# A change to a kernel

A Trainium2 kernel in raw Bass. Each change is traced through the code before it is run; then its result is given, and at the end why.

## The inputs

From the reference program:

~~~python
D_MODEL = 1024
BATCH = 1
SEQ = 256
DEPTH = 2
N_BRANCH = 4
MIX_W = D_MODEL // N_BRANCH
HEAD_DIM = 64
CONV_A_K = 31
NA_HEADS = MIX_W // HEAD_DIM
NA_ROWS = 8
NA_COLS = 16
GRID_W = 64
DIL_HEADS = MIX_W // HEAD_DIM
DIL_PAIRS = ((128, 1), (512, 4), (2048, 16))
SWA_Q_HEADS = MIX_W // HEAD_DIM
SWA_KV_HEADS = SWA_Q_HEADS // 2
SWA_WINDOW = 128
Q_BLOCK = 128
ROPE_THETA = 500000.0
ROPE_DIMS = HEAD_DIM // 4
D_FF = 2816
FFN_CONV_K = 3
EPS = 1e-6
NEG_INF = -1e30
IN_SIZES = (
    N_BRANCH * D_MODEL,
    2 * MIX_W,
    3 * NA_HEADS * HEAD_DIM,
    3 * DIL_HEADS * HEAD_DIM,
    SWA_Q_HEADS * HEAD_DIM,
    2 * SWA_KV_HEADS * HEAD_DIM,
)
N_IN = sum(IN_SIZES)
IN_SPLITS = [int(s) for s in np.cumsum(IN_SIZES)[:-1]]
DEPTH_2 = 1
CHUNK = 128
SSD_INNER = D_MODEL
SSD_HEADDIM = 64
SSD_HEADS = SSD_INNER // SSD_HEADDIM
SSD_GROUPS = 2
SSD_STATE = 128
SSD_CONV = 4
SSD_CONV_DIM = SSD_INNER + 2 * SSD_GROUPS * SSD_STATE
LRU_WIDTH = D_MODEL
LRU_BLOCKS = 4
def setup_inputs(seed=0):
    out = dict(first_inputs(seed))
    for name, value in second_inputs(seed + 1).items():
        if name != "x":
            out[name + "_2"] = value
    return out
def setup_inputs(seed=0):
    import zlib
    import numpy as np
    out = dict(_drawn_inputs(seed))
    spreads = {}
    factors = {'g_mix': 3.23,
     'gate_b': 8.0,
     'a_conv_b': 4.246,
     'a_ln_g': 3.628,
     'a_ln_b': 8.0,
     'na_qn': 8.0,
     'na_kn': 8.0,
     'na_rpb': 3.077,
     'dil_qn': 8.0,
     'dil_kn': 8.0,
     'swa_qn': 8.0,
     'swa_kn': 8.0,
     'swa_sink': 8.0,
     'ffn_conv_b': 4.457,
     'norm_mix_2': 3.556,
     'ssd_conv_b_2': 5.661,
     'ssd_norm_2': 29.068,
     'lru_conv_b_2': 8.386,
     'lru_b_a_2': 35.22,
     'lru_b_i_2': 50.322,
     'norm_ffn_2': 14.743,
     'ffn_conv_b_2': 21.062,
     'norm_final_2': 23.243,
     'ssd_d_2': 64.0}
    for name, (base, spread) in spreads.items():
        noise = np.random.default_rng([zlib.crc32(name.encode()), seed]).standard_normal(out[name].shape)
        drawn = base * np.exp(spread * noise) if base else spread * noise
        out[name] = __import__('jax').numpy.asarray(drawn.astype(out[name].dtype))
    for name, factor in factors.items():
        out[name] = (out[name] * factor).astype(out[name].dtype)
    return out
~~~

## The kernel

This version passes the check below. Parts that the changes do not touch are left out, as marked.

~~~python
from contextlib import ExitStack, contextmanager
import numpy as np
import concourse.bass as bass
from concourse import mybir
F32 = mybir.dt.float32
F32R = mybir.dt.float32r
ALU = mybir.AluOpType
ACT = mybir.ActivationFunctionType
AX = mybir.AxisListType.X
P = 128
T = 256
D = 1024
CH = D // P
# ... lines 14 to 16 left out
RING = 4
# ... lines 18 to 48 left out
    at, out = 0, {}
# ... lines 50 to 76 left out
        self.n, self.loops, self.n_loops, self.last = {}, [], 0, None
# ... lines 78 to 84 left out
    def skip(self, sem, k=1, role="wait"):
        self.n[(sem.name, role)] = self.n.get((sem.name, role), 0) + k * STEP.get(sem.name, 1)
    def next(self, sem, k=1, role="wait"):
        self.skip(sem, k, role)
        return self.value(sem, role)
    def inc(self, sem, k=1):
        self.skip(sem, k, "made")
        self.last = sem
        return k * STEP.get(sem.name, 1)
# ... lines 94 to 99 left out
        before = dict(self.n)
# ... lines 101 to 108 left out
def program(nc, t, per_trip, found, blocks=3):
    with ExitStack() as ctx:
# ... lines 111 to 117 left out
        w_hi = [sb(f"w_hi{s}", D, F32R) for s in range(RING)]
        w_lo = [sb(f"w_lo{s}", D, F32R) for s in range(RING)]
        both = sb("both", 2 * CH * T, F32R)
        h_hi, h_lo = (both, 0), (both, 1)
# ... lines 122 to 132 left out
        A2R, _ = columns([("v", 2 * D), ("y", CH * T), ("p", 2 * W15)])
# ... lines 134 to 136 left out
        pre = sb("pre", 4 * T)
# ... lines 138 to 142 left out
        def a2(name, lo, n, parts=P, table=A2):
            lo = lo + table[name]
            return arena[0:parts, lo:lo + n] if isinstance(lo, int) else arena[0:parts, bass.ds(lo, n)]
# ... lines 146 to 173 left out
        def gain_rows(at, n=1):
# ... lines 175 to 177 left out
        def bank(b, lo=0, n=512):
            return psum[:, b * 512 + lo:b * 512 + lo + n]
        def tok(buf, half, lo=0, n=D):
            return buf[:, half * D + lo:half * D + lo + n]
        def slot(s):
            return bank(4 + s, 0, T)
# ... lines 184 to 188 left out
        def low_part(k):
            return bank(4 + k, T, T), a1("sc", k * T, T)
# ... lines 191 to 201 left out
        def chunk(buf, c, n=1):
            if isinstance(buf, tuple):
                return part_of(buf, c, 0, T)
            return buf[:, c * T:(c + n) * T] if isinstance(c, int) else buf[:, bass.ds(c * T, n * T)]
        raw_full = [signal(f"raw_full{s}", 16) for s in range(RING)]
        hi_ready, lo_ready = signal("hi_ready"), signal("lo_ready")
        unit_done = signal("unit_done")
        slot_free = signal("slot_free")
        act_free = signal("act_free")
# ... lines 211 to 222 left out
        low_out, sum_ready, inverse_ready = signal("low_out"), signal("sum_ready"), signal("inverse_ready")
        root_rows, factors, rows_ready = signal("root_rows"), signal("factors"), signal("rows_ready")
        sd_ready, rest_ready, hf_ready = signal("sd_ready"), signal("rest_ready"), signal("hf_ready")
        hhi_ready, hlo_ready = signal("hhi_ready"), signal("hlo_ready")
# ... lines 227 to 260 left out
        def _(sp):
# ... lines 262 to 267 left out
            def load_group(at, u, s):
# ... lines 269 to 275 left out
                unit = t["units"][at + first:at + first + step * (n - 1) + 1:step, :, lo:lo + D // n].rearrange("u p c -> p u c")
                sp.dma_start(raw[s][:, :].rearrange("p (u c) -> p u c", u=n), unit).then_inc(raw_full[s], d.inc(raw_full[s]))
            def load_four(first, step, part, s):
                sp.wait_ge(hi_ready, d.next(hi_ready))
                sp.wait_ge(lo_ready, d.next(lo_ready))
                unit = t["units"][first:first + 3 * step + 1:step, :, part * T:(part + 1) * T].rearrange("u p c -> p u c")
# ... lines 282 to 289 left out
            def load(index, s):
                sp.wait_ge(hi_ready, d.next(hi_ready))
                sp.wait_ge(lo_ready, d.next(lo_ready))
                unit = t["units"][index] if isinstance(index, int) else t["units"][bass.ds(index, 1)].rearrange("a p c -> p (a c)")
# ... lines 294 to 331 left out
            def load_columns(first, k, s):
# ... lines 333 to 335 left out
                unit = t["units"][at:at + 7:2, :, lo:lo + T].rearrange("u p c -> p u c")
# ... lines 337 to 353 left out
        def _(pool):
# ... lines 355 to 367 left out
        def _(act):
# ... lines 369 to 374 left out
            def high(n=1):
                for _ in range(n):
                    loads = 1 if d.loops else loads_of(d.n.get((hi_ready.name, "made"), 0))
                    if not d.loops and d.n.get((hi_ready.name, "made"), 0) >= total_units:
                        return
                    s = units_hi[0] % RING
                    units_hi[0] += 1
                    act.wait_ge(raw_full[s], d.next(raw_full[s], loads))
                    act.wait_ge(unit_done, d.next(unit_done, 1, "slot"))
                    act.activation(w_hi[s][:, :], raw[s][:, :], ACT.Copy).then_inc(hi_ready, d.inc(hi_ready))
# ... lines 385 to 498 left out
            for layer in range(DEPTH):
# ... lines 500 to 517 left out
                for k in range(2):
                    high()
                    act.wait_ge(unit_done, d.next(unit_done))
                    act.activation(a1("sg", k * T, T), slot(2 + k), ACT.Sigmoid).then_inc(sg_ready, d.inc(sg_ready))
                act.activation(small[:, 57:58], small[:, 60:61], ACT.Sqrt)
                def spread_gains():
                    act.wait_ge(gain_out, d.next(gain_out))
                    if layer == 0:
                        act.wait_ge(consts1_full, 16)
                        act.wait_ge(gain_out, d.next(gain_out))
                        act.activation(ck("hstat", 0, 4 * ROPE), bank(2, 6 * HD, 4 * ROPE), ACT.Copy).then_inc(act_own, d.inc(act_own))
# ... lines 529 to 542 left out
                def queries(g):
# ... lines 544 to 551 left out
                    last.then_inc(act_free, d.inc(act_free, 2))
                def turned_tiles(b, j, n):
                    act.wait_ge(qt_ready, d.next(qt_ready))
                    act.activation(a1("qk", j * T, n * T), bank(b, 0, n * T), ACT.Copy).then_inc(qk_ready, d.inc(qk_ready))
# ... lines 556 to 574 left out
                last.then_inc(act_free, d.inc(act_free, 2))
# ... lines 576 to 586 left out
                for p in range(len(PIECES)):
# ... lines 588 to 593 left out
                    if p == LN_AT + 2:
                        act.wait_ge(var_ready, d.next(var_ready))
                        act.activation(rows[:, :], bank(3, 0, T), ACT.Copy).then_inc(var_out, d.inc(var_out))
# ... lines 597 to 610 left out
                    else:
# ... lines 612 to 616 left out
                        act.activation(chunk(y_hi, 0, 2), a1("sg", 0, 2 * T), ACT.Copy).then_inc(yhi_ready, d.inc(yhi_ready))
# ... lines 618 to 648 left out
                def middle(j, b, k):
                    act.wait_ge(sum_ready, d.next(sum_ready))
# ... lines 651 to 702 left out
            def next_slot():
                slots[0] += 1
                return (slots[0] - 1) % RING
            def take():
# ... lines 707 to 714 stand in the diff
            def parts_high(buf, c, src, n=1):
                act.activation(chunk(y_hi, buf * CH + c, n), src, ACT.Copy).then_inc(yhi2_ready, d.inc(yhi2_ready))
# ... lines 717 to 720 left out
            act.activation(p2("b_a", 0, 2 * CH), p2("b_a", 0, 2 * CH), ACT.Copy, scale=0.5).then_inc(act_own, d.inc(act_own))
# ... lines 722 to 733 left out
            act.activation(small[0:HEADS, 58:59], small[0:HEADS, 58:59], ACT.Copy, scale=-1.0).then_inc(act_own, d.inc(act_own))
            def xbc_silu(c):
                act.wait_ge(conv_done, d.next(conv_done))
                act.activation(a2("xbc", c * T, T), a2("xbc", c * T, T), ACT.Silu).then_inc(silu_ready, d.inc(silu_ready))
# ... lines 738 to 755 left out
            for k, factor in enumerate((-4.0, 4.0)):
                act.activation(small[:, 24 + CH * k:32 + CH * k], small[:, 16:24], ACT.Copy, scale=factor).then_inc(act_own, d.inc(act_own))
# ... lines 758 to 767 left out
            for b in range(4):
                for k in range(4):
# ... lines 770 to 773 left out
                    name, bias, c = (("r", "b_a"), ("i", "b_i"))[k // 2] + (2 * b + k % 2,)
                    act.activation(a2(name, c * T, T), slot(next_slot()), ACT.Tanh, scale=0.5, bias=p2(bias, c))\
# ... lines 776 to 792 stand in the diff
                if q < 2:
                    for k in (2 * q, 2 * q + 1):
# ... lines 795 to 799 left out
            def gate_rows(first=False):
# ... lines 801 to 803 left out
                for half in range(2):
                    act.activation(pre[:, half * 512:(half + 1) * 512], bank(4 + next_slot()), ACT.Sigmoid).then_inc(act_out, d.inc(act_out))
            def branch_passes():
                d.skip(unit_done, 4)
# ... lines 808 to 814 stand in the diff
            for g in range(2):
                high(4)
# ... lines 817 to 819 left out
            for h in range(HEADS):
                act.wait_ge(seg_ready, d.next(seg_ready))
                act.activation(seg(h), seg(h), ACT.Exp).then_inc(dec_ready, d.inc(dec_ready))
                if h % 2 == 0:
                    high()
                    d.skip(unit_done)
                    next_slot()
                elif 3 <= h < 11:
                    act.wait_ge(yh_ready, d.next(yh_ready))
                    load_segments((h + 5) // 2)
            d.skip(yh_ready, CH - 4)
            for c in range(CH):
                act.activation(chunk(pre, (c + 2) % RING), slot(take()), ACT.Silu).then_inc(act_free, d.inc(act_free))
                if c:
                    act.wait_ge(prod_ready, d.next(prod_ready))
                    act.activation(a2("seg", (c - 1) % 4 * T, T), a2("xbc", (c - 1) * T, T), ACT.Square)\
                        .then_inc(sq_ready, d.inc(sq_ready))
            act.wait_ge(prod_ready, d.next(prod_ready))
            act.activation(a2("seg", (CH - 1) % 4 * T, T), a2("xbc", (CH - 1) * T, T), ACT.Square)\
                .then_inc(sq_ready, d.inc(sq_ready))
            def head_square(h):
                act.wait_ge(ryf_ready, d.next(ryf_ready))
# ... lines 842 to 848 stand in the diff
                    head_square(h - 2)
                gate_high(2 * h + 1)
# ... lines 851 to 854 left out
                if h in (1, 2):
                    for q in (2 * h - 2, 2 * h - 1):
                        act.wait_ge(hf_ready, d.next(hf_ready))
                        act.activation(chunk(y_hi, CH + 2 * q, 2), a2("xbc", 2 * q * T, 2 * T), ACT.Copy)\
                            .then_inc(yhi2_ready, d.inc(yhi2_ready))
            head_square(RET_H - 2)
            def head_high(y):
                act.wait_ge(prod_ready, d.next(prod_ready))
                act.activation(chunk(y_hi, y), ar("y", y * T, T), ACT.Copy).then_inc(yhi2_ready, d.inc(yhi2_ready))
# ... lines 864 to 882 left out
            def merged_highs(first):
                pair = next_slot(), next_slot()
                act.wait_ge(mt_ready, d.next(mt_ready))
                for c in range(first, first + 4):
                    if c - first >= 2:
                        act.wait_ge(mlo_ready, d.next(mlo_ready))
                    act.activation(chunk(y_hi, CH + c), merged_turned(pair, c), ACT.Copy).then_inc(mhi_ready, d.inc(mhi_ready))
# ... lines 890 to 912 left out
            def middle(j, b, s):
                act.wait_ge(sum_ready, d.next(sum_ready))
# ... lines 915 to 962 left out
        def _(pe):
            d = Desk(pe, "pe", per_trip, found)
            n_units, n_slots = [0], [0]
            def next_slot():
                s = n_slots[0] % RING
                n_slots[0] += 1
                return s
# ... lines 970 to 973 left out
            def blocks_of(w, k):
                return w[:, k * P:(k + 1) * P]
            def unit():
                s = n_units[0] % RING
                n_units[0] += 1
                pe.wait_ge(lo_ready, d.next(lo_ready))
                return s
            def linear_unit(src_hi, src_lo, first=None, free=slot_free):
                s = unit()
                o = slot(next_slot())
                if free is not None:
                    pe.wait_ge(free, d.next(free))
                for c in range(CH):
                    if first is not None:
                        pe.wait_ge(first, d.next(first))
# ... lines 989 to 998 stand in the diff
                    last = pe.matmul(slot(k), blocks_of(w_lo[s], c), chunk(h_hi, c), start=False, stop=(c == CH - 1), skip_group_check=True)
                last.then_inc(unit_done, d.inc(unit_done))
            pair = []
            def value_part(part):
                s = unit()
                if part == 0:
                    pe.wait_ge(slot_free, d.next(slot_free, 2))
                    pair[:] = [next_slot(), next_slot()]
# ... lines 1007 to 1032 left out
            def last_two(hi, lo, c, ready):
                s = unit()
# ... lines 1035 to 1037 left out
                other = unit()
                pe.wait_ge(ready, d.next(ready))
                token_rows(other, hi, lo, c + 1, 0, True)
# ... lines 1041 to 1046 stand in the diff
                        pe.matmul(bank(7, 0, T), zero[:, 0:P], zero[:, :], start=True, stop=True)
            def turn_norm():
                pe.wait_ge(slot_free, d.value(slot_free, "wait", -RING))
# ... lines 1050 to 1063 left out
                        at = A1["qk"] + TILE_AT[q_tile] * T + r * P
                        ak = A1["qk"] + TILE_AT[k_tile] * T
# ... lines 1066 to 1088 left out
            def last_two_turning(hi, lo, c, ready):
# ... lines 1090 to 1102 left out
                pe.wait_ge(slot_free, d.value(slot_free, "wait", -RING))
# ... lines 1104 to 1109 left out
            def feed_forward(n):
                pair = []
                for _ in range(2):
                    pair.append((unit(), next_slot()))
                    pe.wait_ge(slot_free, d.next(slot_free))
                for c in range(CH):
                    pe.wait_ge(hlo_ready, d.next(hlo_ready))
# ... lines 1117 to 1153 left out
            for layer in range(DEPTH):
# ... lines 1155 to 1158 left out
                def group_unit(g, part):
                    s = unit()
                    if part == 0:
                        free = slot_free if g < 2 else act_free
                        pe.wait_ge(free, d.next(free, 2))
# ... lines 1164 to 1179 left out
                def fill():
                    k, part = divmod(next(parts), 4)
                    s = unit()
                    if part == 0:
                        free = act_free if k < 2 else slot_free
                        pe.wait_ge(free, d.next(free, 2))
# ... lines 1186 to 1215 left out
                pe.wait_ge(act_free, d.value(act_free, "wait", -1))
# ... lines 1217 to 1260 left out
                def branch_unit(n):
                    s = unit()
                    pe.wait_ge(slot_free, d.next(slot_free, 2))
# ... lines 1264 to 1276 left out
                def turn_mixed(g):
                    pe.wait_ge(merged_ready, d.next(merged_ready))
                    pair = None
                    if g:
                        pe.wait_ge(slot_free, d.next(slot_free, 2))
# ... lines 1282 to 1299 left out
                next_slot(), next_slot()
                last_two_turning(y_hi, y_lo, 2 * CH - 2, mlo_ready)
# ... lines 1302 to 1310 stand in the diff
                        linear_unit(src_hi, src_lo)
            def turn_rows(at):
# ... lines 1313 to 1322 stand in the diff
                if c == 8:
                    pe.wait_ge(consts2_full, d.next(consts2_full))
# ... lines 1325 to 1333 left out
            for b in range(4):
                s = unit()
                for k in range(4):
                    o = slot(next_slot())
                    free = act_free if b and k < 3 else slot_free
                    pe.wait_ge(free, d.next(free))
                    for c in range(2):
                        last = mm3(o, blocks_of(w_hi[s], 2 * k + c), blocks_of(w_lo[s], 2 * k + c),
                                   chunk(y1_hi, 2 * b + c), chunk(y1_lo, 2 * b + c), c == 0, c == 1)
# ... lines 1343 to 1347 left out
                    pe.wait_ge(xdt_ready, d.next(xdt_ready))
                for c in range(2):
# ... lines 1350 to 1358 stand in the diff
                bt, ct = CH + g, CH + GROUPS + g
# ... lines 1360 to 1367 stand in the diff
                for half in range(2):
                    for c in range(2):
# ... lines 1370 to 1373 left out
            def gate_columns(free=slot_free, between=lambda part: None):
                pe.wait_ge(free, d.next(free, 2))
                pair = next_slot(), next_slot()
                for part in range(4):
                    column_part(lambda *at: part_of(h_hi, *at), lambda *at: part_of(h_lo, *at), part, pair)
                    between(part)
            def branch_columns(first, free=slot_free, between=lambda part: None):
                pe.wait_ge(free, d.next(free, 2))
                pair = next_slot(), next_slot()
                for part in range(4):
                    column_part(lambda c, lo, n: y_hi[:, (first + c) * T + lo:(first + c) * T + lo + n],
# ... lines 1385 to 1391 stand in the diff
            gate_columns()
            branch_columns(0)
            pe.wait_ge(cbm_ready, d.next(cbm_ready, GROUPS))
            def ssd_heads(k):
# ... lines 1396 to 1398 left out
                for h in (2 * k, 2 * k + 1):
                    lo = h % 2 * HD
                    pe.wait_ge(m_ready, d.next(m_ready))
                    pe.matmul(psum[lo:lo + HD, b * 512:b * 512 + T], a2("xdt", h * HD, HD), seg(h)[:, 0:T], start=True, stop=False)
                    last = pe.matmul(psum[lo:lo + HD, b * 512 + P:b * 512 + T], a2("xdt", D + h * HD, HD), seg(h)[:, T:W15], start=False, stop=True)
                last.then_inc(yh_ready, d.inc(yh_ready))
            for k in range(CH + 1):
                if k < CH:
                    value_part(k % 2)
                if k == CH:
                    linear_unit(h_hi, h_lo)
                if k:
                    ssd_heads(k - 1)
            d.skip(seg_ready, 2 * CH)
            def ssd_stat(c):
                pe.wait_ge(sq_ready, d.next(sq_ready))
                for half in range(2):
                    last = pe.matmul(bank(0, half, 1), a2("seg", c % 4 * T + half * P, P), ones[:, 0:1],
                                     start=(c == 0 and half == 0), stop=(c == CH - 1 and half == 1), skip_group_check=True)
                return last
            for c in range(CH):
                if c:
                    linear_unit(h_hi, h_lo, free=slot_free if c < RING else act_free)
                if c in (1, 2):
                    pe.wait_ge(ys_ready, d.next(ys_ready))
                if c >= 2:
                    ssd_stat(c - 2)
                if c >= 3:
                    pe.wait_ge(rot_ready, d.next(rot_ready))
                pe.matmul(bank(1 + c % 3, 0, T), c2("perm", 0, P), a2("qk", c * T, T), start=True, stop=True)\
                    .then_inc(pm2_ready, d.inc(pm2_ready))
            def ret_scores(h):
                kt, qt = RET_H + h, h
                pe.matmul(bank(1, 0, T), a2("qk", kt * T, P), a2("qk", qt * T, T), start=True, stop=True)
                pe.matmul(bank(1, T, P), a2("qk", kt * T + P, P), a2("qk", qt * T + P, P), start=True, stop=True)\
# ... lines 1434 to 1442 left out
            def ret_stat(h):
                pe.wait_ge(rsq_ready, d.next(rsq_ready))
                for e in range(2):
                    for half in range(2):
                        last = pe.matmul(bank(3, half * RET_H + h, 1), a2("seg", (h % 2 * 2 + e) * T + half * P, P), c2("hot", h * RET_H + h, 1),
# ... lines 1448 to 1454 stand in the diff
                if h == 1:
                    pe.wait_ge(srow_ready, d.next(srow_ready))
# ... lines 1457 to 1463 stand in the diff
                    ret_outputs(h - 1)
# ... lines 1465 to 1481 left out
            def turn_merged(first):
                pe.wait_ge(slot_free, d.next(slot_free, 2))
# ... lines 1484 to 1512 left out
        def _(dve):
# ... lines 1514 to 1524 left out
            def norm(gain, new_params=False, opening=False):
# ... lines 1526 to 1531 left out
                for c in range(CH):
                    dve.wait_ge(hhi_ready, d.next(hhi_ready))
                    dve.scalar_tensor_tensor(chunk(h_lo, c), turned_chunk(c), prm[:, gain + c:gain + c + 1], chunk(h_hi, c).bitcast(F32), ALU.mult, ALU.subtract)\
                        .then_inc(hlo_ready, d.inc(hlo_ready))
                d.skip(turned, 4)
            def residual():
                for q in range(4):
# ... lines 1539 to 1543 left out
                    dve.tensor_tensor(part, part, bank(q), ALU.add).then_inc(x_ready, d.inc(x_ready))
# ... lines 1545 to 1548 left out
            def add_low(k):
                dve.wait_ge(low_out, d.next(low_out))
                dve.tensor_tensor(slot(k), slot(k), low_part(k)[1], ALU.add).then_inc(vec, d.inc(vec))
            def scale_sum(k):
                dve.tensor_tensor(slot(k), slot(k), rstd[:, :], ALU.mult).then_inc(sum_ready, d.inc(sum_ready))
# ... lines 1554 to 1564 left out
            def free_slot(done):
                dve.wait_ge(done, d.made(done))
                dve.sem_inc(slot_free, d.inc(slot_free))
            def late_norm(gain, spare):
                def h_low(c):
                    dve.wait_ge(hhi_ready, d.next(hhi_ready))
                    dve.scalar_tensor_tensor(chunk(h_lo, c), raw_chunk(c, spare), prm[:, gain + c:gain + c + 1], chunk(h_hi, c).bitcast(F32), ALU.mult, ALU.subtract)\
                        .then_inc(hlo_ready, d.inc(hlo_ready))
                def add(q):
                    part = tok(x, q // 2, q % 2 * 512, 512)
                    dve.tensor_tensor(part, part, bank(q), ALU.add).then_inc(x_ready, d.inc(x_ready))
# ... lines 1576 to 1579 left out
                dve.tensor_scalar(small[:, 3:4], small[:, 1:2], 1.0 / D, EPS, ALU.mult, ALU.add).then_inc(rest_ready, d.inc(rest_ready))
# ... lines 1581 to 1588 left out
            def product(b, up, gate, homes, freed):
# ... lines 1590 to 1597 left out
                if freed:
                    dve.wait_ge(flo_ready, d.made(flo_ready))
                    dve.sem_inc(slot_free, d.inc(slot_free, freed))
# ... lines 1601 to 1612 left out
            def softmax_scores(p):
                q_tile = PIECES[p][0]
                for h in range(2):
# ... lines 1616 to 1626 left out
                    both = bank(h).rearrange("p (r k) -> p r k", r=2)
                    if q_tile >= SWA_TILE:
                        dve.reduce_max(small[:, c:c + 2], both, AX).then_inc(vec, d.inc(vec))
# ... lines 1630 to 1633 left out
                    else:
                        dve.reduce_max(small[:, c + 2:c + 4], both, AX, negate=True).then_inc(negm_ready, d.inc(negm_ready))
# ... lines 1636 to 1665 left out
            for layer in range(DEPTH):
# ... lines 1667 to 1672 left out
                dve.wait_ge(slot_free, d.made(slot_free))
# ... lines 1674 to 1687 left out
                def rope(g):
# ... lines 1689 to 1704 left out
                    for half in range(2):
                        dve.wait_ge(vec, d.made(vec, 1))
                        dve.tensor_tensor(whole[half], whole[half], other[half], ALU.add).then_inc(vec, d.inc(vec))
# ... lines 1708 to 1715 left out
                def gate_sums(k):
# ... lines 1717 to 1723 left out
                    dve.sem_inc(slot_free, d.inc(slot_free, 2))
# ... lines 1725 to 1771 left out
                def mix(k):
# ... lines 1773 to 1777 left out
                    for half in range(2):
                        here = bank(4 + pair[half])
                        out = mixed_tokens(half, g * 512, 512) if first else here
                        dve.scalar_tensor_tensor(out, gate_home(k, half), 1.0, here, ALU.add, ALU.mult).then_inc(vec, d.inc(vec))
                    if not first:
                        for half in range(2):
# ... lines 1784 to 1786 left out
                            dve.tensor_tensor(part, part, bank(4 + pair[half]), ALU.add).then_inc(done, d.inc(done))
                    dve.wait_ge(d.last, d.made(d.last))
                    dve.sem_inc(slot_free, d.inc(slot_free, 2))
                def mixed_lows(g, pair):
# ... lines 1791 to 1794 left out
                    if g:
                        dve.wait_ge(mlo_ready, d.made(mlo_ready))
                        dve.sem_inc(slot_free, d.inc(slot_free, 2))
# ... lines 1798 to 1807 left out
                def ffn(j, b, first=False, last=False):
# ... lines 1809 to 1840 left out
                    if first:
                        dve.sem_inc(slot_free, d.inc(slot_free))
# ... lines 1843 to 1858 left out
            def next_slot():
                slots[0] += 1
                return (slots[0] - 1) % RING
# ... lines 1862 to 1867 stand in the diff
                    if k > 1:
                        dve.wait_ge(d.last, d.made(d.last))
                    dve.scalar_tensor_tensor(dst[:, k:T], slot(s)[:, 0:T - k], p2(name, c * per + (taps - 1 - k)), dst[:, k:T], ALU.mult, ALU.add)\
                        .then_inc(final if k == taps - 1 else vec, d.inc(final if k == taps - 1 else vec))
            def release(k=1):
                dve.wait_ge(slot_free, d.made(slot_free))
                dve.memset(small[:, 59:60], 0.0).then_inc(slot_free, d.inc(slot_free, k))
# ... lines 1875 to 1877 left out
            def softplus_argument():
# ... lines 1879 to 1883 left out
                dve.scalar_tensor_tensor(soft, relu, -2.0, bank(3, 0, NSOFT), ALU.mult, ALU.add).then_inc(soft_in, d.inc(soft_in))
            def softplus_ratio():
                dve.wait_ge(soft_exp, d.next(soft_exp))
                dve.tensor_scalar(s_at, bank(2, 0, NSOFT), 2.0, None, ALU.add).then_inc(vec, d.inc(vec))
# ... lines 1888 to 1895 left out
            def softplus_series(first, last):
                for k in range(first, last - 2, -2):
                    dve.wait_ge(vec, d.made(vec))
                    dve.scalar_tensor_tensor(soft, soft, 1.0 / k, q_at, ALU.add, ALU.mult).then_inc(vec, d.inc(vec))
            def softplus_result():
                dve.wait_ge(vec, d.made(vec))
                dve.scalar_tensor_tensor(t_at, soft, 1.0, ratio, ALU.add, ALU.mult).then_inc(vec, d.inc(vec))
                dve.wait_ge(d.last, d.made(d.last))
                dve.scalar_tensor_tensor(a2("tab", 0, 2 * HEADS), t_at[:, 0:2 * HEADS], 2.0, relu[:, 0:2 * HEADS], ALU.mult, ALU.add)\
                    .then_inc(vec, d.inc(vec))
                dve.scalar_tensor_tensor(small[:, 16:24], t_at[:, 2 * HEADS:NSOFT], 2.0, relu[:, 2 * HEADS:NSOFT], ALU.mult, ALU.add)\
                    .then_inc(soft_out, d.inc(soft_out))
            def parts_low(buf, c, src, n=1):
                dve.wait_ge(yhi2_ready, d.next(yhi2_ready))
                dve.tensor_tensor(chunk(y_lo, buf * CH + c, n), src, chunk(y_hi, buf * CH + c, n).bitcast(F32), ALU.subtract)\
# ... lines 1911 to 1917 stand in the diff
                    parts_low(1, c - 2, a2("xb", (c - 2) * T, 2 * T), 2)
# ... lines 1919 to 1925 stand in the diff
                    parts_low(1, CH - 2, a2("xb", (CH - 2) * T, 2 * T), 2)
                if c == 1:
# ... lines 1928 to 1938 left out
            for b in range(4):
                dve.wait_ge(act_free, d.next(act_free, 4))
                for _ in range(4):
                    next_slot()
                d.skip(unit_done)
                two = 2 * b * T, 2 * T
                dve.scalar_tensor_tensor(a2("i", *two), a2("i", *two), 1.0, a2("xb", *two), ALU.add, ALU.mult)\
                    .then_inc(conv_done, d.inc(conv_done))
                dve.wait_ge(xt_ready, d.next(xt_ready))
                for half in range(2):
                    src = bank(1 - b % 2).rearrange("p (c s h f) -> p s c h f", c=2, s=2, h=2)[:, half]
                    out = a2("xdt", half * D + b * T, T).rearrange("p (c h f) -> p c h f", c=2, h=2)
# ... lines 1951 to 1967 stand in the diff
                        dve.tensor_tensor(a2("cb", g * W15, W15), bank(1 - g, 0, W15), c2("causal", 0, W15), ALU.mult)\
# ... lines 1969 to 1973 left out
                for c in (2 * q, 2 * q + 1):
                    dve.tensor_tensor_scan(a2("r", c * T, T), a2("xb", c * T, T), a2("i", c * T, T), 0.0, ALU.mult, ALU.add)\
# ... lines 1976 to 1991 stand in the diff
                dve.sem_inc(slot_free, d.inc(slot_free, 2))
            def gated_rows(g, pair, first=False, final=False):
                d.skip(unit_done, 4)
                dve.wait_ge(unit_done, d.next(unit_done, 4))
                for half in range(2):
                    here, done = bank(4 + pair[half]), branch_out if half else vec
                    out = merged_tokens(half, g * 512, 512) if first else here
                    dve.tensor_tensor(out, here, pre[:, half * 512:(half + 1) * 512], ALU.mult).then_inc(done, d.inc(done))
                if not first:
                    dve.wait_ge(vec, d.made(vec))
                    dve.wait_ge(branch_out, d.made(branch_out))
                    for half in range(2):
                        part, done = merged_tokens(half, g * 512, 512), merged_ready if half and final else vec
                        dve.tensor_tensor(part, part, bank(4 + pair[half]), ALU.add).then_inc(done, d.inc(done))
# ... lines 2006 to 2008 left out
                dve.sem_inc(slot_free, d.inc(slot_free, 2))
# ... lines 2010 to 2012 left out
            dve.wait_ge(slot_free, d.made(slot_free))
            for k in range(CH + 2):
# ... lines 2015 to 2033 left out
                if k % 2 and k < CH:
                    dve.wait_ge(unit_done, d.next(unit_done, 2))
                    for half in range(2):
                        dve.tensor_copy(ar("v", half * D + (k - 1) * P, 2 * P), slot(next_slot()))\
                            .then_inc(slot_free, d.inc(slot_free))
            dve.wait_ge(ys_ready, d.made(ys_ready))
            for c in range(CH):
                d.skip(unit_done)
                next_slot()
                dve.wait_ge(act_free, d.next(act_free))
                dve.tensor_tensor(a2("xbc", c * T, T), a2("xbc", c * T, T), chunk(pre, (c + 2) % RING), ALU.mult)\
                    .then_inc(prod_ready, d.inc(prod_ready))
                dve.wait_ge(pm2_ready, d.next(pm2_ready))
                tmp = chunk(mixf, c % 2)
                dve.tensor_tensor(a2("qk", c * T, T), a2("qk", c * T, T), c2("cos", 0, T), ALU.mult)\
# ... lines 2049 to 2052 left out
                dve.tensor_tensor(a2("qk", c * T, T), a2("qk", c * T, T), tmp, ALU.add)\
                    .then_inc(rot_ready, d.inc(rot_ready))
            def ret_copy(h):
                dve.wait_ge(ry_ready, d.next(ry_ready))
# ... lines 2057 to 2064 stand in the diff
                dve.wait_ge(rs_ready, d.next(rs_ready))
                dve.tensor_tensor(ar("p", h % 2 * W15, W15), bank(1, 0, W15), c2("decay", h * W15, W15), ALU.mult)\
# ... lines 2067 to 2117 left out
            dve.sem_inc(slot_free, d.inc(slot_free, RING))
            d.skip(unit_done, CH - 1)
            late_norm(P2["g_ffn"], SPARE2)
            def ffn2(j, b, first=False, last=False):
# ... lines 2122 to 2134 left out
                dve.wait_ge(sum_ready, d.made(sum_ready))
# ... lines 2136 to 2204 left out
def block1_layout(a):
# ... lines 2206 to 2213 left out
    for l in range(DEPTH):
# ... lines 2215 to 2218 left out
        qk = np.concatenate([na + np.arange(512), dil + np.arange(512), sq + swa_heads, kv + np.arange(128)])
# ... lines 2220 to 2269 left out
def block2_layout(a):
    w = a["w_in_2"][0]
    o = np.cumsum([0, 1024, 1536, 16, 1024, 1024, 512, 512, 1024, 1024, 3072])
    z, xbc, dt, ly, lx, qk, v, g, gates = (cols(w, np.arange(lo, hi)) for lo, hi in (
# ... lines 2274 to 2325 left out
~~~

## The check

Each version is built for the chip and then run in the instruction-level simulator with its race detector on. The run must end, and the outputs must be finite and agree with the reference within bounds. A version can fail by a data race, a semaphore race, a deadlock, NaN or inf, wrong values, a read of memory that it has not written, or a refusal by the build. The simulator fills memory that was never written with NaN and refuses most reads of bytes that still belong to an earlier tile. The race detector takes semaphore waits and drains, with what follows from them, as order. Queue order serves between TensorE's matmuls and transposes, except in the row-tile case below; on another engine it does not order a compute instruction's write after an earlier compute instruction's read, whatever the distance. It also counts as data races, when nothing orders them, two engines on one PSUM bank and 32-partition quadrant, reads included; two matmuls from different row tiles of one tiling mode into one bank and quadrant; and two Pool instructions in which different Q7 cores both read or both write the same 16 partitions, the cores being counted from each operand's start partition. A wait on an engine's compute instruction covers its earlier compute instructions. Most reads of SBUF or PSUM bytes last written under another tensor's name are refused, padding included.

## Change 1, to the kernel above

~~~diff
--- before.py
+++ after.py
@@ -707,8 +707,16 @@
                 high()
                 act.wait_ge(unit_done, d.next(unit_done))
                 return next_slot()
+            def take_sum():
+                s = take()
+                act.activation(chunk(pre, s), low_part(s)[0], ACT.Copy).then_inc(low_out, d.inc(low_out))
+                act.wait_ge(sum_ready, d.next(sum_ready))
+                return s
+            def query_part(c):
+                act.wait_ge(unit_done, d.next(unit_done))
+                act.activation(a2("qk", c * T, T), slot(next_slot()), ACT.Copy).then_inc(low_out, d.inc(low_out))
             def middle_tap(dst, tap, bias):
-                s = take()
+                s = take_sum()
                 act.wait_ge(init, 1)
                 act.activation(dst, slot(s), ACT.Identity, scale=tap, bias=bias)\
                     .then_inc(pre_ready, d.inc(pre_ready))
@@ -776,17 +784,15 @@
                         .then_inc(act_free, d.inc(act_free))
                     if k % 2:
                         high()
-                d.skip(unit_done)
-                next_slot()
                 decays(b)
+                query_part(b)
             def load_segments(k):
                 for h in (2 * k, 2 * k + 1):
                     act.dma_start(seg(h)[:, 0:T], acs_rows[h:h + 1].broadcast_to([P, T])).then_inc(seg_full[k % 4], d.inc(seg_full[k % 4]))
             act.wait_ge(acs_saved, d.next(acs_saved))
             for q in range(4):
                 high()
-                d.skip(unit_done)
-                next_slot()
+                query_part(RING + q)
                 load_segments(q)
                 if q == 0:
                     act.wait_ge(m2_ready, d.next(m2_ready, 4))
@@ -808,7 +814,7 @@
                 next_slot(), next_slot()
             for c in range(CH + 2):
                 if c < CH:
-                    act.activation(a2("merged", c * T, T), slot(take()), ACT.Gelu_apprx_tanh).then_inc(act_free, d.inc(act_free))
+                    act.activation(a2("merged", c * T, T), slot(take_sum()), ACT.Gelu_apprx_tanh).then_inc(act_free, d.inc(act_free))
                 if c >= 2:
                     act.wait_ge(prod_ready, d.next(prod_ready))
                     parts_high(0, c - 2, bank(2 + c % 2, 0, T))
@@ -842,7 +848,7 @@
                 act.activation(a2("seg", h % 2 * 2 * T, 2 * T), ar("y", 2 * h * T, 2 * T), ACT.Square)\
                     .then_inc(rsq_ready, d.inc(rsq_ready))
             def gate_high(c):
-                act.activation(a2("xdt", c * T, T), slot(take()), ACT.Silu).then_inc(act_free, d.inc(act_free))
+                act.activation(a2("xdt", c * T, T), slot(take_sum()), ACT.Silu).then_inc(act_free, d.inc(act_free))
             for h in range(RET_H):
                 gate_high(2 * h)
                 if h >= 2:
@@ -989,10 +995,11 @@
                     last = mm3(o, blocks_of(w_hi[s], c), blocks_of(w_lo[s], c), chunk(src_hi, c), chunk(src_lo, c),
                                c == 0, c == CH - 1)
                 last.then_inc(unit_done, d.inc(unit_done))
-            def up_unit():
+            def up_unit(free=slot_free):
                 s = unit()
                 k = next_slot()
-                pe.wait_ge(slot_free, d.next(slot_free))
+                if free is not None:
+                    pe.wait_ge(free, d.next(free))
                 for c in range(CH):
                     pe.matmul(bank(4 + k), blocks_of(w_hi[s], c), both[:, 2 * c * T:2 * (c + 1) * T], start=(c == 0), stop=False, skip_group_check=True)
                 for c in range(CH):
@@ -1041,6 +1048,15 @@
                 token_part(s, hi, lo, c, 1, 1).then_inc(unit_done, d.inc(unit_done))
                 pe.wait_ge(ready, d.next(ready))
                 token_rows(other, hi, lo, c + 1, 1, True).then_inc(unit_done, d.inc(unit_done))
+            def first_unit():
+                s = unit()
+                k = next_slot()
+                pe.wait_ge(slot_free, d.next(slot_free))
+                for c in range(CH):
+                    pe.wait_ge(hlo_ready, d.next(hlo_ready))
+                    pe.matmul(bank(4 + k), blocks_of(w_hi[s], c), both[:, 2 * c * T:2 * (c + 1) * T], start=(c == 0), stop=False, skip_group_check=True)
+                    last = pe.matmul(slot(k), blocks_of(w_lo[s], c), chunk(h_hi, c), start=False, stop=(c == CH - 1), skip_group_check=True)
+                last.then_inc(unit_done, d.inc(unit_done))
             def keep_warm(n):
                 with d.loop(n // 8) as _:
                     for _ in range(8):
@@ -1302,9 +1318,9 @@
                 feed_forward(FF1 - 2)
                 last_two(f_hi, f_lo, 0, flo_ready)
             turn_norm()
-            linear_unit(h_hi, h_lo, hlo_ready)
+            first_unit()
             for _ in range(3):
-                linear_unit(h_hi, h_lo)
+                up_unit()
             def linear_units(n, src_hi=h_hi, src_lo=h_lo):
                 with d.loop(n // RING) as _:
                     for _ in range(RING):
@@ -1313,10 +1329,11 @@
                 for half in range(2):
                     last = pe.transpose(bank(3, half * HEADS, HEADS), a2("dt", at + half * P, P, HEADS), ident[0:HEADS, 0:HEADS])
                 last.then_inc(turn_ready, d.inc(turn_ready))
-            for _ in range(CH - RING + 1):
-                linear_unit(h_hi, h_lo)
+            for _ in range(CH - RING):
+                up_unit()
+            linear_unit(h_hi, h_lo)
             for c in range(SSD_T):
-                linear_unit(h_hi, h_lo, free=None if c == 3 else slot_free)
+                up_unit(free=None if c == 3 else slot_free)
                 if c == 0:
                     pe.wait_ge(row_ready, d.next(row_ready))
                     turn_rows(0)
@@ -1350,9 +1367,9 @@
                     for half in range(2):
                         last = pe.transpose(bank(1 - b % 2, (c * 2 + half) * P, P), a2("xbc", (2 * b + c) * T + half * P, P), ident)
                 last.then_inc(xt_ready, d.inc(xt_ready))
-                linear_unit(h_hi, h_lo, free=act_free)
-            linear_unit(h_hi, h_lo, free=act_free)
-            linear_unit(h_hi, h_lo, free=act_free)
+                up_unit(free=act_free)
+            up_unit(free=act_free)
+            up_unit(free=act_free)
             pe.wait_ge(silu_ready, d.next(silu_ready, SSD_T - CH))
             pe.wait_ge(xdt_ready, d.next(xdt_ready, 2))
             for g in range(GROUPS):
@@ -1360,8 +1377,8 @@
                 pe.matmul(bank(1 - g, 0, T), a2("xbc", bt * T, P), a2("xbc", ct * T, T), start=True, stop=True)
                 last = pe.matmul(bank(1 - g, T, P), a2("xbc", bt * T + P, P), a2("xbc", ct * T + P, P), start=True, stop=True)
                 last.then_inc(cb_ready, d.inc(cb_ready))
-            linear_unit(h_hi, h_lo, free=act_free)
-            linear_unit(h_hi, h_lo)
+            up_unit(free=act_free)
+            up_unit()
             def column_part(hi, lo, part, pair):
                 s = unit()
                 w = [w[s].rearrange("p (u c x) -> p c u x", u=4, c=2) for w in (w_hi, w_lo)]
@@ -1385,7 +1402,7 @@
                                 lambda c, lo, n: y_lo[:, (first + c) * T + lo:(first + c) * T + lo + n], part, pair)
                     between(part)
             for c in range(CH):
-                linear_unit(h_hi, h_lo, free=slot_free if c < RING else act_free)
+                up_unit(free=slot_free if c < RING else act_free)
             gate_columns(act_free)
             pe.wait_ge(ylo2_ready, d.next(ylo2_ready, CH))
             branch_columns(0, act_free)
@@ -1448,7 +1465,7 @@
                                          start=(h == 0 and e == 0 and half == 0), stop=(h == RET_H - 1 and e == 1 and half == 1), skip_group_check=True)
                 return last
             for h in range(RET_H):
-                linear_unit(h_hi, h_lo, free=act_free)
+                up_unit(free=act_free)
                 if h == 0:
                     ssd_stat(CH - 2)
                     ssd_stat(CH - 1).then_inc(stat_ready, d.inc(stat_ready))
@@ -1457,7 +1474,7 @@
                     for half in range(2):
                         last = pe.matmul(bank(0, half * P, P), spread_of(half), ident, start=True, stop=True)
                     last.then_inc(sbc_ready, d.inc(sbc_ready))
-                linear_unit(h_hi, h_lo, free=act_free)
+                up_unit(free=act_free)
                 if h >= 2:
                     ret_stat(h - 2)
                 if h:
@@ -1862,6 +1879,15 @@
             def take():
                 dve.wait_ge(unit_done, d.next(unit_done))
                 return next_slot()
+            def take_sum():
+                s = take()
+                dve.wait_ge(low_out, d.next(low_out))
+                dve.tensor_tensor(slot(s), slot(s), chunk(pre, s), ALU.add).then_inc(sum_ready, d.inc(sum_ready))
+                return s
+            def query_sum(c):
+                s = take()
+                dve.wait_ge(low_out, d.next(low_out))
+                dve.tensor_tensor(a2("qk", c * T, T), a2("qk", c * T, T), low_part(s)[0], ALU.add).then_inc(slot_free, d.inc(slot_free))
             def shifted_taps(dst, s, name, c, per, taps, final):
                 dve.wait_ge(pre_ready, d.next(pre_ready))
                 for k in range(1, taps):
@@ -1911,7 +1937,7 @@
                     .then_inc(ylo2_ready, d.inc(ylo2_ready))
             norm(P2["g_mix"], new_params=True)
             for c in range(CH):
-                s = take()
+                s = take_sum()
                 shifted_taps(a2("xb", c * T, T), s, "lru_conv", c, 5, 4, conv_done)
                 release()
                 if c and c % 2 == 0:
@@ -1919,7 +1945,7 @@
             d.skip(unit_done)
             next_slot()
             for c in range(SSD_T):
-                s = take()
+                s = take_sum()
                 shifted_taps(a2("xbc", c * T, T), s, "ssd_conv", c, 5, 4, conv_done)
                 release()
                 if c == 0:
@@ -1951,17 +1977,15 @@
                     dts = a2("tab", half * HEADS + 4 * b, 4).rearrange("p (c h f) -> p c h f", c=2, h=2)
                     dve.tensor_tensor(out, src, dts.to_broadcast([P, 2, 2, HD]), ALU.mult)\
                         .then_inc(xdt_ready if half else vec, d.inc(xdt_ready if half else vec))
-                s = take()
-                dve.tensor_copy(a2("qk", b * T, T), slot(s)).then_inc(slot_free, d.inc(slot_free))
                 dve.wait_ge(a_ready, d.next(a_ready))
                 dve.tensor_tensor(bank(2 + b % 2), a2("xb", *two), a2("xb", *two), ALU.mult).then_inc(vec, d.inc(vec))
                 dve.wait_ge(d.last, d.made(d.last))
                 dve.wait_ge(at_ready, d.next(at_ready))
                 dve.scalar_tensor_tensor(a2("r", *two), bank(2 + b % 2), 1.0, a2("r", *two), ALU.add, ALU.mult)\
                     .then_inc(m2_ready, d.inc(m2_ready))
+                query_sum(b)
             for q in range(4):
-                s = take()
-                dve.tensor_copy(a2("qk", (RING + q) * T, T), slot(s)).then_inc(slot_free, d.inc(slot_free))
+                query_sum(RING + q)
                 if q == 2:
                     for g in range(GROUPS):
                         dve.wait_ge(cb_ready, d.next(cb_ready))
@@ -1976,16 +2000,16 @@
                         .then_inc(vec, d.inc(vec))
             dve.wait_ge(vec, d.made(vec))
             for c in range(CH):
-                d.skip(unit_done)
-                next_slot()
+                take_sum()
+                if c >= 2:
+                    parts_low(0, c - 2, bank(2 + c % 2, 0, T))
                 dve.wait_ge(act_free, d.next(act_free))
                 if c >= 2:
                     dve.wait_ge(ylo2_ready, d.made(ylo2_ready))
                 dve.tensor_tensor(bank(2 + c % 2, 0, T), a2("r", c * T, T), a2("merged", c * T, T), ALU.mult)\
                     .then_inc(prod_ready, d.inc(prod_ready))
-                if c:
-                    parts_low(0, c - 1, bank(3 - c % 2, 0, T))
-            parts_low(0, CH - 1, bank(3, 0, T))
+            for m in (CH - 2, CH - 1):
+                parts_low(0, m, bank(2 + m % 2, 0, T))
             def free_gates():
                 dve.wait_ge(act_out, d.next(act_out, 2))
                 next_slot(), next_slot()
@@ -2057,8 +2081,7 @@
                 dve.tensor_copy(ar("y", 2 * h * T, 2 * T), bank(2)).then_inc(ryf_ready, d.inc(ryf_ready))
             for h in range(RET_H):
                 for _ in range(2):
-                    d.skip(unit_done)
-                    next_slot()
+                    take_sum()
                 dve.wait_ge(act_free, d.next(act_free, 2))
                 if h:
                     ret_copy(h - 1)
~~~

### Trace

**Step 1. The diff, hunk by hunk.**
- ACT 707: new `take_sum` (copies bank 4+s, columns T..2T, to `pre` chunk s; `low_out`, `sum_ready`). New `query_part` (slot to `qk`, `low_out`). `middle_tap` uses `take_sum`.
- ACT 776: `d.skip(unit_done)`/`next_slot()` become `query_part`, after `decays(b)` and in the q loop.
- ACT 808 and 842: the Gelu and Silu gates use `take_sum`.
- PE 989: `up_unit` gets `free`. PE 1041: `first_unit` is added.
- PE 1302 to 1457: `linear_unit` becomes `first_unit` or `up_unit`; one plain `linear_unit` remains as the ninth.
- DVE 1862: `take_sum` and `query_sum` are added. DVE 1911 and 1919: both convolution loops take sums.
- DVE 1951: the copies into `qk` become `query_sum`, at the end of the b body.
- DVE 1976: the Gelu loop sums, and `parts_low` now lags by two. DVE 2057: two `take_sum` per head.

**Step 2. Is the arithmetic complete?**
`up_unit` multiplies `w_hi` by `both[:, 2 * c * T:2 * (c + 1) * T]`, 512 columns, so one bank holds w_hi·h_hi in columns 0..255 and w_hi·h_lo in 256..511. Then `w_lo` times `chunk(h_hi, c)` adds into columns 0..255. The low half must be added to the high half to give the same three products. `first_unit` interleaves these per c. Its c=0 wide matmul has start=True, and every later one start=False. The PSUM page of the Trainium skill says the first clears the whole bank's bits and later ones accumulate where the bits are set, so the first `w_lo` matmul adds onto written columns. It waits `hlo_ready` before each c, as `first=hlo_ready` did. The eight waits are kept.

**Step 3. Unit and slot counts.**
PE at the convolutions: 1 + 3 + (CH-RING)=4 gives 8 units, slots 0,1,2,3,0,1,2,3. The ninth is the plain one, slot 0. DVE does `d.skip(unit_done)`, `next_slot()` for it. Then come 12 `up_unit`s. At c=3 the index is 12, slot 0, last used by the plain unit (index 8). It has `free=None`, so there is no count, as before. PE waited `row_ready` at c=0. Every `up_unit` of the changed lines has a `take_sum` on both ACT and DVE, or for the queries `query_part` and `query_sum`. No wide unit is left unsummed.

**Step 4. Convolution handshake.**
ACT, s=0: wait `unit_done`, copy bank 4 columns T..2T to `pre` chunk 0, `low_out`, wait `sum_ready`, then Identity from slot 0, `pre_ready`. DVE: wait `unit_done`, wait `low_out`, `slot(0) += pre[0]`, `sum_ready`, then `shifted_taps` waits `pre_ready`. The bank is touched in the order PE, ACT, DVE, ACT, DVE, each by a semaphore. `release()` waits and increments `slot_free` last, so the next PE write to bank 4 is behind all of them. The rewrite of `pre[0]` at c=4 follows `sum_ready` of c=0. The add has one PSUM input and one SBUF input, which is legal for VectorE.

**Step 5. Does ACT, now held to DVE's pace, deadlock in the convolution loops?**
ACT cannot pass tap c+1 before DVE starts c+1. At c=2 DVE calls `parts_low(1, 0, ...)`, which waits `yhi2_ready`. A cycle would need ACT to issue that part only after tap 3. The ACT loop body and the softplus calls are in left-out lines, so this stays a residual risk without a printed cycle.

**Step 6. Gate loop b.**
PE uses five slots per b. For b=0, relative indices 0..3 are gates and 4 is the query, reusing gate 0's slot under `act_free`. For b=1, gates k=0..2 reuse gates 1..3 (`act_free`) and k=3 reuses the query (`slot_free`), freed by `query_sum(0)`. In ACT the four Tanh and `decays(0)` come first, then `query_part` takes relative slot 0. DVE does four `next_slot()` and `query_sum` the fifth: the same slot. ACT reads columns 0..T before `low_out`; DVE reads T..2T after it. This is no bank collision, and ACT's write of `qk` precedes DVE's read.
Cycle question: DVE waits `a_ready` and `at_ready` before `query_sum(b)`. ACT does `decays(b)` before `query_part(b)`. The orders agree. The old DVE `take()` was ahead of `a_ready`; the bank 2+b%2 write after it still waits for `a_ready`.

**Step 7. Loop q.**
Indices 20..23 reuse 16,17,18 (`act_free`) and 19 (`slot_free` from `query_sum(3)`). ACT at q=2 now waits on the unit that PE issues after `silu_ready`, `xdt_ready` and the `cb` matmuls. The printed `xdt_ready` comes from DVE's finished b loop. The silu calls are left out, but the count is waited before DVE's q=2 too, and ACT's q body is partly hidden only under `if q < 2`. The `m2_ready` wait for four comes after `query_part(4)`, and DVE finishes b=3 independently. No cycle shows.

**Step 8. Gelu loop.**
c=0: both sides take slot s, sum, Gelu, `act_free`; DVE multiplies into bank 2. c=1 does the same with bank 3. c=2: DVE does `take_sum`, then `parts_low(0, 0, bank 2)` waits `yhi2_ready`; ACT has passed `sum_ready` for 2, does Gelu 2, waits `prod_ready` of 0, reads bank 2 and increments. DVE then writes bank 2 behind its own `ylo2_ready` wait. c=7: part 5, bank 3. The tail takes parts 6 and 7 from banks 2 and 3; ACT's c=8 and 9 supply them. The old lag of one would have made DVE wait on ACT's next iteration, which needs the next sum; the move closes that. For slots, c<4 waits `slot_free` from queries 20..23, and later ones wait `act_free`. Gelu follows `sum_ready`, so PE is behind DVE's add also.

**Step 9. Is `pre` free at each use?**
`gate_rows` writes `pre` after the last `sum_ready` wait. The later Silu loop writes `chunk(pre, (c + 2) % RING)`, and DVE reads it before `prod_ready`. ACT waits the eighth `prod_ready` before the last Square, hence before `gate_high(0)`. That closes the overwrite.

**Step 10. Retention loop.**
The old DVE body h already waited two `act_free`, so it needed both gates. The new need is that gate 2h wants DVE body h-1 finished. For h=2, body 1 holds `ret_copy(0)`, which needs PE's `ret_outputs(0)`, issued in PE trip 1. Body 2's `ret_copy(1)` needs PE trip 2, where `ret_stat(0)` wants `head_square(0)`, which ACT does after gate 4, before gate 5. DVE is meanwhile in its second `take_sum`, after the first sum, so ACT moves. At h=1 the `srow_ready` wait stands between units 2 and 3. If it were made in DVE body 1 the old code would have hung as well, because body 1 waited both gates.

**Step 11. Semaphore counts.**
`low_out` is incremented by ACT only and `sum_ready` by DVE only in the printed lines, with one `d.next` for each. Later `middle` also uses `d.next(sum_ready)`, so an imbalance at entry would have weakened the earlier version too. No second incrementer is printed.

**Step 12. `qk` readers.**
PE's `perm` matmuls read `qk` after the `slot_free` waits of the Gelu units for queries 20..23, the last of which covers DVE's earlier adds.

**Step 13. Weighing.**
No printed line gives a fault. The riskiest new access is the full-bank write over a slot whose low half ACT copies and whose high half DVE updates. In the Gelu and gate loops it is closed by ACT's `sum_ready` wait before its `act_free` increment, and in the convolution loops by `release()`. The remaining doubt is a wait cycle in the hidden ACT convolution lines. The forecast is that the version will pass.

Verdict before the run: it passes the check (chance of passing: 79 in 100).

### Result

The version passed the check. It also gave the right result on a Trainium2 chip.

## Why change 1 passed

A near version was refused by the build:

~~~text
AssertionError: tensor_tensor: in0 and in1 cannot both be in PSUM; an instruction reads at most one non-scalar input from PSUM (copy one to SBUF first)
  line 2336, in build: program(nc, t, per_trip, found)
  line 1528, in program: @block.vector
  line 1934, in _: s = take_sum()
  line 1883, in take_sum: dve.tensor_tensor(slot(s), slot(s), low_part(s)[0], ALU.add).then_inc(sum_ready, d.inc(sum_ready))
~~~

From that version to this one (the hunks that bear on the fault; 6 others are left out):

~~~diff
--- before.py
+++ after.py
@@ -709,8 +709,11 @@
                 return next_slot()
             def take_sum():
-                high()
-                d.skip(unit_done)
+                s = take()
+                act.activation(chunk(pre, s), low_part(s)[0], ACT.Copy).then_inc(low_out, d.inc(low_out))
                 act.wait_ge(sum_ready, d.next(sum_ready))
-                return next_slot()
+                return s
+            def query_part(c):
+                act.wait_ge(unit_done, d.next(unit_done))
+                act.activation(a2("qk", c * T, T), slot(next_slot()), ACT.Copy).then_inc(low_out, d.inc(low_out))
             def middle_tap(dst, tap, bias):
                 s = take_sum()
@@ -782,7 +785,6 @@
                     if k % 2:
                         high()
-                d.skip(unit_done)
-                next_slot()
                 decays(b)
+                query_part(b)
             def load_segments(k):
                 for h in (2 * k, 2 * k + 1):
@@ -791,6 +793,5 @@
             for q in range(4):
                 high()
-                d.skip(unit_done)
-                next_slot()
+                query_part(RING + q)
                 load_segments(q)
                 if q == 0:
@@ -1881,6 +1882,11 @@
             def take_sum():
                 s = take()
-                dve.tensor_tensor(slot(s), slot(s), low_part(s)[0], ALU.add).then_inc(sum_ready, d.inc(sum_ready))
+                dve.wait_ge(low_out, d.next(low_out))
+                dve.tensor_tensor(slot(s), slot(s), chunk(pre, s), ALU.add).then_inc(sum_ready, d.inc(sum_ready))
                 return s
+            def query_sum(c):
+                s = take()
+                dve.wait_ge(low_out, d.next(low_out))
+                dve.tensor_tensor(a2("qk", c * T, T), a2("qk", c * T, T), low_part(s)[0], ALU.add).then_inc(slot_free, d.inc(slot_free))
             def shifted_taps(dst, s, name, c, per, taps, final):
                 dve.wait_ge(pre_ready, d.next(pre_ready))
@@ -1972,6 +1978,4 @@
                     dve.tensor_tensor(out, src, dts.to_broadcast([P, 2, 2, HD]), ALU.mult)\
                         .then_inc(xdt_ready if half else vec, d.inc(xdt_ready if half else vec))
-                s = take()
-                dve.tensor_tensor(a2("qk", b * T, T), slot(s), low_part(s)[0], ALU.add).then_inc(slot_free, d.inc(slot_free))
                 dve.wait_ge(a_ready, d.next(a_ready))
                 dve.tensor_tensor(bank(2 + b % 2), a2("xb", *two), a2("xb", *two), ALU.mult).then_inc(vec, d.inc(vec))
@@ -1980,7 +1984,7 @@
                 dve.scalar_tensor_tensor(a2("r", *two), bank(2 + b % 2), 1.0, a2("r", *two), ALU.add, ALU.mult)\
                     .then_inc(m2_ready, d.inc(m2_ready))
+                query_sum(b)
             for q in range(4):
-                s = take()
-                dve.tensor_tensor(a2("qk", (RING + q) * T, T), slot(s), low_part(s)[0], ALU.add).then_inc(slot_free, d.inc(slot_free))
+                query_sum(RING + q)
                 if q == 2:
                     for g in range(GROUPS):
~~~

Each wide unit leaves two partial sums in one PSUM bank: `slot(s)` and `low_part(s)[0]`, which is `bank(4 + k, T, T)`. They have to be added together, and that is where the change could most easily break.

The near version gave both to one VectorE instruction: `dve.tensor_tensor(slot(s), slot(s), low_part(s)[0], ALU.add)`. The build refused it, naming in0 and in1. The deciding rule is in the message: an instruction reads at most one non-scalar input from PSUM. The Trainium skill's PSUM page agrees and adds that the chip reads a second such input as zeros without an error. The near version's query adds had the same operand pair; the message names only `take_sum`.

Here ScalarE copies the low part to SBUF first, `act.activation(chunk(pre, s), low_part(s)[0], ACT.Copy)`. VectorE waits `low_out` and adds `chunk(pre, s)`. For queries, `query_part` puts the high part in `qk`, so `query_sum` reads one SBUF and one PSUM operand.

Against the kernel before the change, the sums of `take_sum` add a handshake in both directions: VectorE waits `low_out` for the copy, and ScalarE waits `sum_ready`, which the near version already had. In the Gelu loop, the part of c-1 comes in ScalarE's trip c+1, behind the sum of c+1. `parts_low(0, c - 2, bank(2 + c % 2, 0, T))` after `take_sum()` keeps VectorE from waiting for it too early. The hang that the lag of one would cause is not run.

The trace in hindsight. The forecast was right. Step 4 decided it with "one PSUM input and one SBUF input"; step 8 closed the Gelu lag correctly. For `query_sum`, step 6 gave the columns and the order but did not state operand legality; the code has `qk` in SBUF and only `low_part(s)[0]` in PSUM. Steps 5, 7 and 11 leaned on left-out lines: the convolution trips, the q body and the semaphore counts. The pass settles that the simulator met no hang or race there, and the chip run gave the right result.

To carry over. When a change splits a result into two PSUM partial sums, check that each VectorE add takes at most one tensor input from PSUM, and trace the waits that the extra copy to SBUF and the add put between the two engines.
